# A change to a kernel

A Trainium2 kernel in raw Bass. Each change is traced through the code before it is run; then its result is given, and at the end why.

## The inputs

From the reference program:

~~~python
D_MODEL = 2048
BATCH = 1
SEQ = 256
DEPTH = 1
DEC_BATCH = 8
DEC_SEQ = 4
PAST_LEN = 1024
PAGE_SIZE = 128
A_HEADS = 8
A_DQK = 128
A_DV = 256
A_QK_W = A_HEADS * A_DQK
A_V_W = A_HEADS * A_DV
A_CHUNK = 64
GATE_CAP = 15.0
B_HEADS = 16
B_Q_LORA = 512
B_KV_LORA = 512
B_NOPE = 128
B_ROPE = 64
B_QK = B_NOPE + B_ROPE
B_V = 128
ROPE_THETA = 10000.0
Q_BLOCK = 128
ATTN_SCALE = B_QK ** -0.5
D_FF = 5632
CONV_W = 3
EPS = 1e-6
IN_SPLITS = (A_QK_W, A_QK_W, A_V_W, A_V_W, A_HEADS, A_HEADS, B_Q_LORA, B_KV_LORA, B_ROPE, D_MODEL, D_MODEL)
D_IN = sum(IN_SPLITS)
kernel_name = 'hybrid_mlstm_mla_convffn_step'
~~~

The reference program's inputs, by name, type and shape:

~~~text
x_prompt: float32 [1, 256, 2048]
x_sample: float32 [8, 4, 2048]
cache_kv_latent: float32 [1, 80, 128, 512]
cache_k_rope: float32 [1, 80, 128, 64]
state_mlstm_C: float32 [1, 8, 8, 128, 256]
state_mlstm_n: float32 [1, 8, 8, 128]
state_mlstm_m: float32 [1, 8, 8]
state_conv: float32 [1, 8, 2, 11264]
page_table: int32 [8, 8]
g_attn_norm: float32 [1, 2048]
w_in: float32 [1, 2048, 11344]
b_gates: float32 [1, 16]
g_q_a: float32 [1, 512]
w_uq: float32 [1, 512, 16, 192]
g_qk_nope_q: float32 [1, 128]
g_qk_rope_q: float32 [1, 32]
g_kv_a: float32 [1, 512]
w_uk: float32 [1, 512, 16, 128]
w_uv: float32 [1, 512, 16, 128]
g_qk_nope_k: float32 [1, 128]
g_qk_rope_k: float32 [1, 32]
g_mlstm_out: float32 [1, 2048]
w_branch_a: float32 [1, 2048, 2048]
w_branch_b: float32 [1, 2048, 2048]
w_out: float32 [1, 2048, 2048]
g_ffn_norm: float32 [1, 2048]
w_up: float32 [1, 2048, 11264]
w_conv: float32 [1, 3, 11264]
b_conv: float32 [1, 11264]
w_down: float32 [1, 5632, 2048]
~~~

## The kernel

This version passes the check below. Parts that the changes do not touch are left out, as marked.

~~~python
from contextlib import ExitStack
import math
import numpy as np
import concourse.bass as bass
from concourse import mybir
F32 = mybir.dt.float32
F32R = mybir.dt.float32r
I32 = mybir.dt.int32
ALU = mybir.AluOpType
ACT = mybir.ActivationFunctionType
AX = mybir.AxisListType
P = 128
D = 2048
KC = D // P
S_P, NB, S_S = 256, 8, 4
N_S = NB * S_S
T = S_P + N_S
# ... lines 18 to 22 left out
BH, QL, KVL, NOPE, ROPE, BV = 16, 512, 512, 128, 64, 128
LC = KVL // P
# ... lines 25 to 53 left out
def need(eng, sem, value):
    if isinstance(value, int) and value < 1:
        return
    eng.wait_ge(sem, value)
class Own:
    def __init__(self, sem):
        self.sem, self.count = sem, At(0)
# ... lines 61 to 124 left out
def build(nc, A, O):
    ctx = ExitStack()
    def sb(stack, name, shape, dt=F32):
        return stack.enter_context(nc.sbuf_tensor(name, shape, dt))
# ... lines 129 to 131 left out
    def sem(name):
        phase_sems.append(nc.alloc_semaphore(name=name))
        return phase_sems[-1]
# ... lines 135 to 149 left out
    with ctx:
        bank = [ctx.enter_context(nc.psum_tensor(f"bank{i}", [P, 512], F32)) for i in range(8)]
# ... lines 152 to 155 left out
        stage_at = nc.sbuf_base - 16 * KC * P
# ... lines 157 to 161 left out
        ARENA = nc.sbuf_base - 2 * XB - 2 * WB
        def arena(name, shape, at, dt=F32):
            assert at + 4 * math.prod(shape[1:]) <= 2 * XB + 2 * WB
            return nc.alloc_sbuf_tensor_at(name, shape, dt, offset=ARENA + at)
# ... lines 166 to 212 left out
        def split_lo(dve, n, width=P, kc=KC):
# ... lines 214 to 217 left out
            dve.tensor_tensor(lo, a, h.bitcast(F32), ALU.subtract).then_inc(w_lo, 1)
# ... lines 219 to 244 left out
        krr_at = nc.sbuf_base - 4 * 3 * 2 * ROPE
        rk_new = sb(kept, "rk_new", [P, BH])
        RAW, QD = 4, P // 4
        RC = P + QD
        raw = sb(kept, "raw", [P, RAW, 4 * RC])
        raw_at = nc.sbuf_base - 16 * RAW * RC
# ... lines 251 to 260 left out
        DEAD = nc.sbuf_base + 4 * BH * T
        uk_more = nc.alloc_sbuf_tensor_at("uk_more", [P, 16 * BLK], F32R, offset=DEAD)
        uk_more_f = nc.alloc_sbuf_tensor_at("uk_more_f", [P, 16 * BLK], F32, offset=DEAD)
        uk_x = nc.alloc_sbuf_tensor_at("uk_x", [P, 4, 2, XKEY], F32, offset=DEAD + 4 * 16 * BLK)
# ... lines 265 to 270 left out
        uk_all = nc.alloc_sbuf_tensor_at("uk_all", [P, 8 * KC * P // 2 + (2 * XB + 2 * WB) // 4], F32R, offset=STAGE)
# ... lines 272 to 274 left out
        uk_all_f = nc.alloc_sbuf_tensor_at("uk_all_f", [P, 8 * KC * P // 2 + (2 * XB + 2 * WB) // 4], F32, offset=STAGE)
# ... lines 276 to 313 left out
        def quadrant(g):
            return slice(g * QD, (g + 1) * QD)
# ... lines 316 to 325 left out
        uk_diff = lasting("uk_diff")
# ... lines 327 to 334 left out
        class Norm:
# ... lines 336 to 361 left out
            def vector(self, dve):
# ... lines 363 to 365 left out
                for c in range(self.n):
# ... lines 367 to 374 left out
                    if self.H is not None and c >= 1:
                        self.low(dve, c - 1)
                if self.H is not None:
                    self.low(dve, self.n - 1)
            def lo0(self):
                return self.h0
            def low(self, dve, c):
                dve.wait_ge(nm["hi"], self.h0 + c + 1)
                dve.tensor_tensor(self.L[:, c, :], self.buf["y"][:, c % 2, :], self.H[:, c, :].bitcast(F32), ALU.subtract).then_inc(nm["lo"], 1)
# ... lines 384 to 391 left out
        GW = 2 * BQK
        QCH, KCH, VCH = 0, BH // 2, BH // 2 + 4
        HB = BH // 2
        W0 = ROPE + 2 * AH
        h2 = ROPE // 2
        with ExitStack() as heads:
            x_reg = sb(heads, "x_reg", [P, 3 * D])
# ... lines 399 to 404 stand in the diff
            rb = sb(heads, "rb", [P, T])
            ssx = sb(heads, "ssx", [P, 6])
            rc = sb(heads, "rc", [P, T])
            gq = sb(heads, "gq", [P, 2])
            krg = sb(heads, "krg", [P, 3, W0])
            rot = sb(heads, "rot", [P, 4, 3, h2])
            xT_reg = sb(heads, "xT_reg", [P, KC * T])
            assert DEAD + 4 * (16 * BLK + 8 * XKEY) <= nc.sbuf_base - 4 * HB * T
            ckvT = sb(heads, "ckvT", [P, LC, T])
            c_tok = sb(heads, "c_tok", [P, 3, KVL])
# ... lines 415 to 420 left out
            sqkr = arena("sqkr", [P, T], 2 * XB + WB + 12288)
            ssrb = arena("ssrb", [P, S_P], 2 * XB + WB + 13440)
            kr2 = arena("kr2", [P, T], 2 * XB + WB + 14464)
# ... lines 424 to 429 stand in the diff
            sqq = x_reg[:, BH * T:BH * T + 4 * T].rearrange("p (s t) -> p s t", s=4)
            junk = KT[:].rearrange("p h s -> p (h s)")
            norm_t = rw[:].rearrange("p (t m) -> p t m", t=3)
# ... lines 433 to 436 left out
            hi_third = nc.alloc_sbuf_tensor_at("hi_third", [P, KC * P], F32R, offset=raw_at)
            first_hi = (ws["hi"][:, 0, :], ws["hi"][:, 1, :], hi_third[:])
            lo_third = nc.alloc_sbuf_tensor_at("lo_third", [P, KC * P], F32R, offset=stage_at + 8 * KC * P)
            first_lo = (ws["lo"][:, 0, :], ws["lo"][:, 1, :], lo_third[:])
            cqH, cqL = (nc.alloc_sbuf_tensor_at(x, [P, LC, T], F32R, offset=raw_at + i * 4 * LC * T)[:] for i, x in enumerate(("cqH", "cqL")))
# ... lines 442 to 467 left out
            c_done = sem("c_done")
            a_sum, a_rt, a_rc, a_n = (sem("a_" + x) for x in ("sum", "rt", "rc", "n"))
# ... lines 470 to 475 left out
            r_t, r_sq, r_sum, r_ss, ct_t, ct_ev = (
                sem("kr_" + x) for x in ("t", "sq", "sum", "ss", "ctt", "ctev"))
            k_mm, k_sq, k_smp, k_sum, k_add, k_rt, k_rc, k_new, k_nadd, k_nrt = (
# ... lines 479 to 484 stand in the diff
                sem("e_" + x) for x in ("s", "sc", "sm", "mx", "ex", "rc", "nm", "t", "tev", "o", "oev"))
            def slot_of(i):
                return (N0 + i) % 4
            def landed(eng, i):
                eng.wait_ge(c_land[slot_of(i)], 16 * (i // 4 + 1))
            def chunk_of(i, width):
                return stage[:, slot_of(i), 0:LC * width].rearrange("p (k m) -> p k m", k=LC)
            PAIRS = BH // 2
            def uq_part(which, p):
                return ws[which][:, (p + 1) % 2, 0:LC * GW].rearrange("p (k m) -> p k m", k=LC)
            with nc.Block() as blk:
                @blk.sync
                def _(sp):
                    sp.dma_start(cst[:, 0:NID], table_dram[:, 0:NID]).then_inc(id_in, 16)
                    sp.dma_start(x_tok[0:N_S, 2, :], A["x_sample"].rearrange("b s d -> (b s) d")).then_inc(x_in2, 16)
                    for t in range(2):
                        for h in range(2):
                            half = slice(h * D // 2, (h + 1) * D // 2)
# ... lines 503 to 525 left out
                    def read(i):
                        if i < KCH:
                            sp.wait_ge(uq_lo, i + 1)
                        elif i < VCH:
                            sp.wait_ge(u_t, 4 * (i - KCH) + 4)
                        else:
                            sp.wait_ge(v_mm, 2 * (i - VCH) + 2)
                    def chunk(i):
# ... lines 534 to 537 left out
                        view, c0, width = ((uq_v, i * GW, GW) if i < KCH else (uk_v, (i - KCH) * 512, 512) if i < VCH else
                                           (uv_v, (i - VCH) * 512, 512))
                        sp.dma_start(chunk_of(i, width), view[:, :, c0:c0 + width]).then_inc(c_land[slot_of(i)], 16)
# ... lines 541 to 549 left out
                    for i in range(7, VCH):
# ... lines 551 to 557 left out
                    for i in range(VCH, VCH + 4):
# ... lines 559 to 567 left out
                    read(VCH + 1)
# ... lines 569 to 572 left out
                    for p in range(PAIRS):
                        out(p)
                        if p == 2:
                            read(VCH + 2)
                            uk_again(0)
                            read(VCH + 3)
                            uk_again(1)
                @blk.tensor
                def _(pe):
# ... lines 582 to 589 left out
                    def turn_x(c):
                        chunk_ = slice(c * P, (c + 1) * P)
# ... lines 592 to 598 left out
                    def high_half(n, k):
# ... lines 600 to 604 left out
                        w_ = first_hi[n][:, k * P:(k + 1) * P]
                        pe.matmul(out_, w_, xnH[:, k, :], start=k == 0, stop=False)
                        return pe.matmul(out_, w_, xnL[:, k, :], start=False, stop=False)
# ... lines 608 to 637 left out
                    def queries(p):
                        w_, wl = uq_part("hi", p), uq_part("lo", p)
# ... lines 640 to 647 left out
                        for a in range(2):
# ... lines 649 to 653 left out
                            cols = slice(a * NOPE, (a + 1) * NOPE)
                            product(bank[(h + 1) % 4][:, 0:T], lambda k: w_[:, k, cols], lambda k: wl[:, k, cols]).then_inc(q_mm, 1)
# ... lines 656 to 658 left out
                        product(bank[4 + p % 2][:, 0:T], lambda k: w_[:, k, 2 * NOPE:], lambda k: wl[:, k, 2 * NOPE:]).then_inc(c_done, 1)
# ... lines 660 to 665 left out
                    def squares(p):
# ... lines 667 to 672 left out
                        for a in range(2):
                            h = 2 * p + a
                            g, j = h % 4, h // 4
                            at = slice(a * ROPE, (a + 1) * ROPE)
# ... lines 677 to 683 left out
                    for p in range(PAIRS):
# ... lines 685 to 694 left out
                    def keys(h):
                        landed(pe, KCH + h // 4)
# ... lines 697 to 700 left out
                        w_ = chunk_of(KCH + h // 4, 512)
                        for k in range(LC):
                            mm = pe.matmul(bank[1 - h % 2][:, 0:T], w_[:, k, h % 4 * P:(h % 4 + 1) * P], ckvT[:, k, :], start=k == 0, stop=k == LC - 1)
                        mm.then_inc(k_mm, 1)
                    def flip(h):
# ... lines 706 to 709 left out
                        w_ = chunk_of(KCH + h // 4, 512)
                        for k in range(LC):
                            tr = pe.transpose(bank[2 + h % 2][:, k * P:(k + 1) * P], w_[:, k, h % 4 * P:(h % 4 + 1) * P], ident)
# ... lines 713 to 734 left out
                    def latent_rows(t):
                        need(pe, ct_ev, t)
                        t0, n = TILES[t]
                        for k in range(LC):
                            tr = pe.transpose(bank[7][0:n, k * P:(k + 1) * P], ckvT[:, k, t0:t0 + n], ident)
                        tr.then_inc(ct_t, 1)
                    pe.wait_ge(a_n, 2 * LC)
                    for h in range(BH + 3):
                        if h < BH:
                            keys(h)
                        if h == 0:
                            turned(PAIRS - 1)
                            squares(PAIRS - 1)
                        if h == 1:
# ... lines 749 to 752 left out
                            pe.wait_ge(q_smp, 3 * PAIRS)
                            b = bank[5][:].rearrange("p (x a s) -> p x a s", a=2, s=N_S)
                            pe.matmul(bank[5][:], ones, smp.rearrange("p h s -> p (h s)"), start=True, stop=False)
                            for a in range(2):
                                at = slice(a * ROPE, (a + 1) * ROPE)
# ... lines 758 to 763 left out
                        if h == 2:
                            pe.wait_ge(s_ev, 1)
                            pe.wait_ge(q_t2, PAIRS)
# ... lines 767 to 770 left out
                            pe.wait_ge(q_rot, PAIRS)
# ... lines 772 to 793 left out
                    def new_keys():
                        pe.wait_ge(k_smp, BH)
                        need(pe, k_add, PAIRS - 1)
                        b = bank[4][0:N_S, 0:BH]
                        pe.matmul(b, sqkr[0:ROPE, S_P:T], ones[0:ROPE, 0:BH], start=True, stop=False)
                        for h in range(BH):
# ... lines 800 to 814 stand in the diff
                            h = 2 * p + a
                            if h < 2:
                                pe.wait_ge(u_ev, BH)
                            elif h < 4:
                                pe.wait_ge(k_add, PAIRS)
# ... lines 820 to 822 left out
                        for t, (c0, c1) in enumerate(((0, P), (P, 3 * P))):
# ... lines 824 to 826 left out
                            for a in range(2):
                                h = 2 * p + a
                                at = slice(a * ROPE, (a + 1) * ROPE)
# ... lines 830 to 840 left out
                    def values(h):
# ... lines 842 to 846 left out
                        cols = slice(h * BV, (h + 1) * BV)
                        pe.matmul(bank[7][:, 0:S_P], vv[:, 0, cols], pT[:, h % 2, 0:S_P], start=True, stop=False)
                        pe.matmul(bank[7][:, P:S_P], vv[:, 1, cols], pT[:, h % 2, S_P:], start=False, stop=True).then_inc(e_o, 1)
                    def step(p):
# ... lines 851 to 856 left out
                        if p + 2 < PAIRS:
# ... lines 858 to 867 left out
                    for p in range(PAIRS):
# ... lines 869 to 871 left out
                def _(act):
# ... lines 873 to 882 left out
                    for t in range(2):
                        for h in range(2):
                            half = slice(h * D // 2, (h + 1) * D // 2)
# ... lines 886 to 889 left out
                    def quarter_high(n, g):
# ... lines 891 to 894 left out
                        part = slice(g * 4 * P, (g + 1) * 4 * P)
# ... lines 896 to 910 left out
                    def uq_high(p):
                        landed(act, p)
                        act.wait_ge(w_done, 8 + min(p, 1))
                        need(act, c_done, p - 1)
                        w_ = chunk_of(p, GW).rearrange("p k (a e) -> p k a e", a=2)
                        h_ = uq_part("hi", p)
                        for k in range(LC):
                            act.activation(h_[:, k, 0:2 * NOPE].rearrange("p (a e) -> p a e", a=2), w_[:, k, :, 0:NOPE], ACT.Copy)
                        ins = act.activation(h_[:, :, 2 * NOPE:].rearrange("p k (a e) -> p k a e", a=2), w_[:, :, :, NOPE:], ACT.Copy)
                        ins.then_inc(uq_hi, 1)
                    def root(i, b):
                        act.wait_ge(a_sum, i + 1)
                        need(act, a_n, LC * i)
                        act.activation(rc[:], b[:, 0:T], ACT.Sqrt, scale=1.0 / QL, bias=eps).then_inc(a_rt, 1)
                    def small(m):
# ... lines 926 to 930 left out
                        dst = cqT if m < 4 else ckvT
# ... lines 932 to 937 left out
                    for n in range(4, 9):
# ... lines 939 to 944 left out
                        if n == 7:
                            act.wait_ge(a_n, LC)
# ... lines 947 to 953 left out
                    def queries(p):
# ... lines 955 to 961 left out
                        act.wait_ge(c_done, p + 1)
                        need(act, q_pm, p - 1)
                        need(act, q_c, p - 1)
                        act.activation(y[:, p % 2, :], bank[4 + p % 2][:, 0:T], ACT.Copy, scale=gq[:, 1:2]).then_inc(q_ra, 1)
                        act.activation(sqr[:, p % 2, :], bank[4 + p % 2][:, 0:T], ACT.Square).then_inc(q_rsq, 1)
                    for p in range(PAIRS):
# ... lines 968 to 973 stand in the diff
                            act.wait_ge(kg_z, 1)
                            kg = bank[6][:, 0:3 * W0].rearrange("p (t e) -> p t e", t=3)
                            act.activation(krg[:, 0:2, :], kg[:, 0:2, :], ACT.Copy).then_inc(kg_ev, 1)
# ... lines 977 to 994 left out
                            act.activation(qlat[:, k, :, 4 * j:4 * j + 4, :], q_, ACT.Copy).then_inc(u_h, 1)
                    def absorbed(j):
                        act.wait_ge(u_q, j + 1)
# ... lines 998 to 1003 stand in the diff
                        act.activation(c_tok[0:n, t, :], bank[7][0:n, :], ACT.Copy).then_inc(ct_ev, 1)
                    for h in range(BH):
                        keys(h)
                        if h == 0:
                            act.wait_ge(q_ind, PAIRS)
# ... lines 1009 to 1028 left out
                        if h >= 6 and h % 4 == 2:
                            absorbed(h // 4 - 1)
                        if h >= 4 and h % 2 == 0:
# ... lines 1032 to 1037 stand in the diff
                        key_root(i)
                    act.wait_ge(k_nadd, 1)
                    act.activation(rk_new[0:N_S], rk_new[0:N_S], ACT.Sqrt, scale=1.0 / BQK, bias=eps[0:N_S]).then_inc(k_nrt, 1)
                    act.wait_ge(xH_out, 16)
                    def values_of(g, t):
                        act.wait_ge(v_mm, 2 * g + t + 1)
# ... lines 1044 to 1064 left out
                    exps(0)
                    exps(1)
                    scaled(0)
# ... lines 1068 to 1075 stand in the diff
                        if p + 1 < PAIRS:
                            exps(2 * p + 2)
                            exps(2 * p + 3)
# ... lines 1079 to 1085 left out
                def _(pool):
                    pool.wait_ge(w_landed[1], 16)
                    for g in range(4):
                        part = slice(g * 4 * P, (g + 1) * 4 * P)
# ... lines 1090 to 1092 left out
                    for p in range(PAIRS):
# ... lines 1094 to 1099 left out
                    pool.wait_ge(c_done, PAIRS)
# ... lines 1101 to 1103 left out
                    for m, g in enumerate((2, 0, 1)):
# ... lines 1105 to 1108 left out
                        pool.tensor_tensor(t1, b12, b11, ALU.subtract).then_inc(uk_diff, 1)
                        pool.tensor_tensor(t3, b22, b12, ALU.subtract).then_inc(uk_diff, 1)
                        pool.wait_ge(uk_diff, 4 * m + 1)
                        pool.tensor_tensor(t2, b22, t1, ALU.subtract).then_inc(uk_diff, 1)
                        pool.wait_ge(uk_diff, 4 * m + 3)
                        pool.tensor_tensor(t4, b21, t2, ALU.subtract).then_inc(uk_diff, 1)
                @blk.vector
                def _(dve):
                    dve.memset(rows[:], 0.0).then_inc(rows_zero, 1)
                    dve.memset(ssx[:], 1.0).then_inc(x_one, 1)
                    for q in (slice(N_S, 2 * N_S), slice(2 * N_S, P)):
# ... lines 1120 to 1135 left out
                    for c in range(KC):
                        dve.wait_ge(x_H, c + 1)
                        dve.scalar_tensor_tensor(xnL[:, c, :], bank[4 + c % 4][:, 0:T], vec[:, G_ATTN + c:G_ATTN + c + 1], xnH[:, c, :].bitcast(F32),
                                                 ALU.mult, ALU.subtract).then_inc(x_L, 1)
                    for n in range(3):
                        dve.wait_ge(x_wh[n], 3)
                        dve.wait_ge(w_hi, n + 1)
                        dve.tensor_tensor(first_lo[n], stage[:, n, :], first_hi[n].bitcast(F32), ALU.subtract).then_inc(w_lo, 1)
                    dve.scalar_tensor_tensor(gq[:, 0:1], vec[:, G_NQ:G_NQ + 1], SCALE, vec[:, G_NK:G_NK + 1], ALU.mult, ALU.mult).then_inc(q_g, 1)
                    dve.scalar_tensor_tensor(gq[:, 1:2], vec[:, G_RQ:G_RQ + 1], SCALE, vec[:, G_RK:G_RK + 1], ALU.mult, ALU.mult).then_inc(q_g, 1)
                    def latent(i, dst, gain):
# ... lines 1147 to 1149 left out
                        for c in range(LC):
                            dve.scalar_tensor_tensor(dst[:, c, :], dst[:, c, :], vec[:, gain + c:gain + c + 1], rc[:], ALU.mult, ALU.mult).then_inc(a_n, 1)
                    def uq_low(p):
                        dve.wait_ge(uq_hi, p + 1)
                        w_ = chunk_of(p, GW).rearrange("p k (a e) -> p k a e", a=2)
                        h_, l_ = uq_part("hi", p), uq_part("lo", p)
                        for k in range(LC):
                            dve.tensor_tensor(l_[:, k, 0:2 * NOPE].rearrange("p (a e) -> p a e", a=2), w_[:, k, :, 0:NOPE],
                                              h_[:, k, 0:2 * NOPE].rearrange("p (a e) -> p a e", a=2).bitcast(F32), ALU.subtract)
                        dve.tensor_tensor(l_[:, :, 2 * NOPE:].rearrange("p k (a e) -> p k a e", a=2), w_[:, :, :, NOPE:],
                                          h_[:, :, 2 * NOPE:].rearrange("p k (a e) -> p k a e", a=2).bitcast(F32), ALU.subtract).then_inc(uq_lo, 1)
                    dve.wait_ge(w_done, 2)
                    for n in range(3, 9):
# ... lines 1163 to 1165 left out
                        if n == 7:
                            dve.wait_ge(cq_hi, 1)
                            dve.tensor_tensor(cqL, cqT[:], cqH.bitcast(F32), ALU.subtract).then_inc(cq_lo, 1)
# ... lines 1169 to 1181 left out
                    def key_rope():
# ... lines 1183 to 1187 left out
                        dve.tensor_tensor(krr[:, :, 0:h2], rot[:, 0], rot[:, 1], ALU.subtract).then_inc(kg_r, 1)
# ... lines 1189 to 1192 left out
                    latent(1, ckvT, G_KVA)
                    key_rope()
                    for p in range(PAIRS):
# ... lines 1196 to 1201 stand in the diff
                    dve.tensor_tensor(smp, qT[:, :, S_P:], smr[:], ALU.mult).then_inc(m_q, 1)
                    sr_ = smr[0:ROPE].rearrange("p (x a) s -> p x a s", a=2)
                    qs_ = qrS[:].rearrange("p (x a) s -> p x a s", a=2)
# ... lines 1205 to 1217 left out
                        dve.tensor_tensor(rkb[:, 2 * i:2 * i + 2, :], bank[4 + i % 2][:].rearrange("p (a s) -> p a s", a=2),
                                          ssrb[:].unsqueeze(1).broadcast_to([P, 2, S_P]), ALU.add).then_inc(k_add, 1)
                    def key_inverse(i):
# ... lines 1221 to 1229 stand in the diff
                            dve.wait_ge(r_sum, 1)
                            dve.tensor_copy(ssrb[:], bank[5][:, 0:S_P]).then_inc(r_ss, 1)
                            dve.wait_ge(r_ss, 1)
                        if h == 6:
                            dve.wait_ge(qd_z, 1)
                            dve.wait_ge(qd_hi, 1)
                            dve.tensor_tensor(qLZ[0:ROPE], bank[7][0:ROPE, :].rearrange("p (b q) -> p b q", b=NB),
                                              qHH[0:ROPE].bitcast(F32), ALU.subtract).then_inc(qd_lo, 1)
# ... lines 1238 to 1244 left out
                    key_inverse(PAIRS - 3)
# ... lines 1246 to 1267 left out
                        dve.wait_ge(e_ex, 2 * h + 2)
                        dve.reciprocal(sums[:, h % 4, :], sums[:, h % 4, :]).then_inc(e_rc, 1)
                    for h in range(2):
# ... lines 1271 to 1276 stand in the diff
                        soft(h)
# ... lines 1278 to 1283 stand in the diff
                    for g, op in early:
                        dve.tensor_copy(uk_key(g, op, 0), uk_source(g, op)).then_inc(uk_eh, 1)
                    for n, (g, op) in enumerate(early):
                        dve.wait_ge(uk_eh, n + 1)
                        dve.tensor_tensor(uk_key(g, op, 1), uk_source(g, op), uk_key(g, op, 0).bitcast(F32), ALU.subtract).then_inc(uk_el, 1)
# ... lines 1289 to 1294 left out
        with ExitStack() as ph:
# ... lines 1296 to 1314 left out
            def key_part(g, s):
                return slice(HH, HH + XKEY) if g == 0 and s == 0 else slice(0, uk_width(g))
            def query_part(s):
                return slice(0, HH) if s == 0 else slice(XKEY, XKEY + HH)
# ... lines 1319 to 1326 left out
            uv_lat = nc.alloc_sbuf_tensor_at("uv_lat", [P, KC * P], F32, offset=nc.sbuf_base)
# ... lines 1328 to 1330 left out
            assert nc.sbuf_base == DEAD
            sb(ph, "room", [P, 16 * BLK + 8 * XKEY])
            vals = nc.alloc_sbuf_tensor_at("vals", [P, 4, KVL], F32, offset=DEAD + 4 * 16 * BLK)
            q_raw = nc.alloc_sbuf_tensor_at("q_raw", [P, LC, HQ], F32, offset=STAGE + 4 * AT_END)
            q_sum = nc.alloc_sbuf_tensor_at("q_sum", [P, 4, 2, HH], F32, offset=STAGE + 4 * (AT_END + 2 * P))
            cnT = nc.alloc_sbuf_tensor_at("cnT", [P, LC, N_S], F32, offset=STAGE + 4 * (AT_END + 4 * P))
            krrS = nc.alloc_sbuf_tensor_at("krrS", [P, P], F32R, offset=STAGE + 4 * (AT_END + 5 * P))
# ... lines 1338 to 1345 left out
            mxw = nc.alloc_sbuf_tensor_at("mxw", [HQ, P], F32, offset=krr_at)
# ... lines 1347 to 1352 left out
            psums = nc.alloc_sbuf_tensor_at("psums", [P, 2, HQ], F32, offset=krr_at + 4 * P)
# ... lines 1354 to 1376 left out
            first_half, second_half = slice(0, KC * P // 2), slice(KC * P // 2, KC * P)
# ... lines 1378 to 1412 left out
            with nc.Block() as blk:
# ... lines 1414 to 1499 left out
                def _(pe):
# ... lines 1501 to 1603 left out
                    def values(b, j0, j1, last=False):
# ... lines 1605 to 1608 left out
                        for j in range(j0, j1):
                            if j == NPG:
                                for x in range(2):
                                    half, cols = slice(x * HQ, (x + 1) * HQ), slice(x * 2 * P, (x + 1) * 2 * P)
# ... lines 1613 to 1619 left out
                            half = slice(j % 2 * HQ, (j % 2 + 1) * HQ)
# ... lines 1621 to 1711 left out
                def _(act):
# ... lines 1713 to 1757 left out
                    def query_high(b):
                        s = b.mod(2)
                        act.wait_ge(q_tmp, b.of(1, 1))
                        act.activation(uk_query(s, slice(0, 2), 0), q_raw[:, :, 0:HH].rearrange("p (o c) w -> p o c w", o=2), ACT.Copy).then_inc(q_hi, 1)
                        act.activation(uk_query(s, slice(2, 3), 0), q_raw[:, 2:, HH:].unsqueeze(1), ACT.Copy).then_inc(q_hi, 1)
                    def query_sum_high(b):
                        s = b.mod(2)
                        act.wait_ge(q_add, b.of(4, 4))
                        act.activation(uk_query(s, slice(3, 7), 0), q_sum[:], ACT.Copy).then_inc(q_hi, 1)
# ... lines 1767 to 1896 left out
                def _(pool):
                    def sums(b, i, n):
# ... lines 1899 to 1905 left out
                        out, x, y, how = ((latents(S1), a21, a22, ALU.add), (latents(S2), latents(S1), a11, ALU.subtract),
                                          (a21, a11, a21, ALU.subtract), (latents(S4), a12, latents(S2), ALU.subtract))[n]
                        pool.tensor_tensor(out, x, y, how).then_inc(f_sum4, 1)
                    def low(b, i, op):
# ... lines 1910 to 1913 left out
                        pool.tensor_tensor(lat[:, op, 1, :], latents(op), lat[:, op, 0, :].bitcast(F32), ALU.subtract).then_inc(a_lo, 1)
                    def query_sums(b):
# ... lines 1916 to 1918 left out
                        for n, (out, x, y) in enumerate(((t1, q12, q11), (t2, q22, t1), (t4, q21, t2), (t3, q22, q12))):
                            need(pool, q_add, b.of(4, n))
                            pool.tensor_tensor(out, x, y, ALU.subtract).then_inc(q_add, 1)
                    def query_low(b, parts):
                        s = b.mod(2)
                        for n, (ops, x) in list(enumerate(((slice(0, 2), q_raw[:, :, 0:HH].rearrange("p (o c) w -> p o c w", o=2)),
                                                           (slice(2, 3), q_raw[:, 2:, HH:].unsqueeze(1)), (slice(3, 7), q_sum[:]))))[parts]:
                            pool.wait_ge(q_hi, b.of(3, n + 1))
                            need(pool, q_part, b.of(3, n))
                            ins = pool.tensor_tensor(uk_query(s, ops, 1), x, uk_query(s, ops, 0).bitcast(F32), ALU.subtract)
                            ins.then_inc(q_part, 1)
                    def batch(b, post, last):
                        for i in range(PR):
                            end_ = last and i == PR - 1
                            if not (b.i is None and b.c == 0 and i == 0):
                                for op in (S1, S4, A22):
                                    low(b, i, op)
# ... lines 1936 to 1938 left out
                            if not end_:
# ... lines 1940 to 1944 left out
                                low(b, i + 1, A11)
                                low(b, i + 1, A12)
# ... lines 1947 to 1949 left out
                                low(b, i + 1, S2)
                                low(b, i + 1, S3)
                            if i == 1 and not last:
                                pool.wait_ge(a_lo, b.of(7 * PR, 7 * (i + 1) + 4))
                                query_low(b + 1, slice(0, 3))
                                pool.wait_ge(q_part, (b + 1).of(3, 3))
                    pool.memset(krrS[:].bitcast(F32), 0.0).then_inc(f_kz, 1)
                    query_low(At(0), slice(0, 2))
                    query_sums(At(0))
                    query_low(At(0), slice(2, 3))
# ... lines 1960 to 1969 left out
                def _(dve):
# ... lines 1971 to 2020 left out
                    def rope_low(b, i):
# ... lines 2022 to 2024 left out
                        low = rope[ROPE:]
                        dve.tensor_tensor(low, latT[ROPE:, :, KVL:], low.bitcast(F32), ALU.subtract).then_inc(f_rl, 1)
# ... lines 2027 to 2057 left out
                    def less(b):
# ... lines 2059 to 2061 left out
                        dve.tensor_tensor(sc[:, a, 0:NPG, :], sc[:, a, 0:NPG, :], mb.unsqueeze(1).broadcast_to([P, NPG, HQ]), ALU.subtract).then_inc(f_sub, 1)
                        dve.tensor_tensor(sc[0:N_S, a, NPG, :], sc[0:N_S, a, NPG, :], mb[0:N_S], ALU.subtract).then_inc(f_sub, 1)
# ... lines 2064 to 2084 left out
                    def uk_low(n, x):
# ... lines 2086 to 2089 left out
                        dve.tensor_tensor(uk_key(g, op, 1), uk_source(g, op), uk_key(g, op, 0).bitcast(F32), ALU.subtract).then_inc(uk_lo, 1)
# ... lines 2091 to 2157 left out
                    def gates(j):
# ... lines 2159 to 2191 left out
                        if j == 4:
# ... lines 2193 to 2196 left out
                            dve.tensor_tensor(dif[:, 0:3, :], nb_[:, 0:3, :], M[:, 0], ALU.subtract)
                            dve.tensor_tensor(dif[:, 3:5, :], ga[:, 0:2, :], M[:, 1, 0:1, :].broadcast_to([P, 2, AH]), ALU.subtract)
                            dve.tensor_tensor(dif[0:N_S, 5, :], ga[0:N_S, 2, :], M[0:N_S, 1, 2, :], ALU.subtract)
                            dve.tensor_tensor(dif[0:N_S, 6, :], m0s[:], M[0:N_S, 0, 2, :], ALU.subtract)
                            dve.tensor_tensor(m_out[:, 0, :], M[:, 1, 0, :], nb_[:, 3, :], ALU.subtract)
                            dve.tensor_tensor(m_out[:, 1, :], M[:, 1, 2, :], nb_[:, 4, :], ALU.subtract)
                            dve.tensor_tensor(dif[0:N_S, 7, :], m0s[:], M[0:N_S, 1, 2, :], ALU.subtract).then_inc(g_cp, 1)
# ... lines 2204 to 2216 left out
                    def first_sum(n):
                        a11, a12, a21, a22 = latents(A11), latents(A12), latents(S3), latents(A22)
                        out_, x, y_, how = ((latents(S1), a21, a22, ALU.add), (latents(S2), latents(S1), a11, ALU.subtract),
                                            (a21, a11, a21, ALU.subtract), (latents(S4), a12, latents(S2), ALU.subtract))[n]
# ... lines 2221 to 2223 left out
                    def first_low(op):
                        dve.wait_ge(a_hi, op + 1)
                        dve.tensor_tensor(lat[:, op, 1, :], latents(op), lat[:, op, 0, :].bitcast(F32), ALU.subtract).then_inc(a_lo, 1)
# ... lines 2227 to 2245 left out
                    low = krrS[ROPE:, 0:N_S]
                    dve.tensor_tensor(low, bM[ROPE:, 0:N_S], low.bitcast(F32), ALU.subtract).then_inc(f_neg, 1)
# ... lines 2248 to 2288 left out
        rin = nc.alloc_sbuf_tensor_at("rin", [P, 2 * FC, 32], F32, offset=(nc.sbuf_usable_end - 4 * 2 * FC * 32) // 32 * 32)
# ... lines 2290 to 2293 left out
        late = nc.sbuf_base - 4 * (KC - GATES) * T
        assert 8 * T + 48 * P <= 4 * (KC - GATES) * T
        DVE_ = DV + 1
        with ExitStack() as ph:
            qT_ = nc.alloc_sbuf_tensor_at("qT_m", [P, 2, T], F32, offset=late)
            kT_ = nc.alloc_sbuf_tensor_at("kT_m", [P, 2, 3 * P], F32, offset=late + 8 * T)
            vT_ = nc.alloc_sbuf_tensor_at("vT_m", [P, 2, 3 * P], F32, offset=late + 8 * T + 24 * P)
# ... lines 2301 to 2365 left out
            def heads_tensor(pe):
                def step(h, j):
# ... lines 2368 to 2412 left out
                    if j >= 4:
# ... lines 2414 to 2420 left out
                        for g in range(4):
                            at = slice(g * N_S, (g + 1) * N_S)
# ... lines 2423 to 2532 left out
            def heads_vector(dve):
                def step(h, j):
# ... lines 2535 to 2577 left out
                    if j == 3:
# ... lines 2579 to 2584 left out
                        for c in range(2):
                            dve.wait_ge(H["H"], h.of(2, c + 1))
                            at = bass.ds(h.of(2, c), 1)
                            dve.tensor_tensor(haL[:, at, :].rearrange("p o t -> p (o t)"), yh[:, c, :],
                                              haH[:, at, :].rearrange("p o t -> p (o t)").bitcast(F32), ALU.subtract).then_inc(H["L"], 1)
# ... lines 2590 to 2631 left out
        hbL = nc.alloc_sbuf_tensor_at("hbL", [P, BH, T], F32R, offset=nc.sbuf_base - 4 * BH * T)
# ... lines 2633 to 2720 left out
        def branch_vector(dve):
            for i in range(GATES):
                n = At(N_A + GATES + i)
                split_lo(dve, n + 1)
                for j, (p, q0, q1) in enumerate(HB_PIECES):
                    if p == i:
                        dve.wait_ge(hb_h, j + 1)
                        dve.tensor_tensor(hbL[:, q0:q1, :], hb[:, q0:q1, :], hbH[:, q0:q1, :].bitcast(F32), ALU.subtract).then_inc(hb_l, 1)
# ... lines 2729 to 2738 left out
            def low(q):
                dve.wait_ge(b_h, q.of(1, 1))
                dve.tensor_tensor(chunk(haL, q), chunk(hT, q), chunk(haH, q).bitcast(F32), ALU.subtract).then_inc(b_l, 1)
            def pair_b(c):
                for m in range(4):
# ... lines 2744 to 2751 left out
                    elif m or c.c or c.i is not None:
                        low(c + (m // 2 - 1))
            b_bodies(dve, pair_b)
            low(At(KC - 1))
# ... lines 2756 to 2766 left out
        cv = nc.alloc_sbuf_tensor_at("cv", [P, 2 * FC, RW], F32, offset=CV_TOP)
# ... lines 2768 to 2773 left out
        sqs = nc.alloc_sbuf_tensor_at("sqs", [P, 3, T], F32, offset=nc.sbuf_base - 16 * EXT)
# ... lines 2775 to 2778 left out
        assert nc.sbuf_base <= CV_TOP
# ... lines 2780 to 2826 left out
        with nc.Block() as blk:
            @blk.sync
            def _(sp):
                heads_sync(sp)
                branch_sync(sp)
                def x_quadrants(c):
                    for q in range(4):
                        part = slice(c * P + 32 * q, c * P + 32 * q + 32)
# ... lines 2835 to 2865 left out
                for t, s in ((0, y_last), (1, y_mid), (2, y_last)):
                    n = TILES[t][1]
                    cols = slice((KC - 2) * P, KC * P)
# ... lines 2869 to 2934 left out
            def _(act):
# ... lines 2936 to 2954 left out
                for g in range(2):
# ... lines 2956 to 2974 left out
                    def y_rows(c, a):
                        places = [bass.ds(c.of(P, a * P + 32 * q), 32) for q in range(4)]
                        act.wait_ge(y_t[a], c.div(2, 1))
                        for q, cols in enumerate(places):
                            at = slice(32 * q, 32 * q + 32)
# ... lines 2980 to 3031 left out
            def _(dve):
# ... lines 3033 to 3045 left out
                def low(c):
                    dve.wait_ge(n_H, c + 1)
                    dve.scalar_tensor_tensor(xnL[:, c, :], hT[:, c, :], vec[:, G_FFN + c:G_FFN + c + 1], xnH[:, c, :].bitcast(F32),
                                             ALU.mult, ALU.subtract).then_inc(n_L, 1)
                def rows(i):
                    dve.wait_ge(rin_in, 16 * 12)
                    part = slice(i * CQ, (i + 1) * CQ)
                    dve.transpose(cv[:, part].rearrange("p k r -> p (k r)"), rin[:, part].rearrange("p k j -> p (k j)")).then_inc(r_ev, 1)
                for c in range(KC):
# ... lines 3055 to 3057 left out
                    if c:
                        low(c - 1)
# ... lines 3060 to 3062 left out
                low(KC - 1)
# ... lines 3064 to 3068 left out
                for g in range(2):
                    def up(j, beyond=False):
                        for m in range(4):
# ... lines 3072 to 3088 left out
                            if m % 2:
# ... lines 3090 to 3098 left out
                                dve.tensor_tensor(act_chunk(j + a, beyond, haL, axL), a32[:, a, :],
                                                  act_chunk(j + a, beyond, haH, axH).bitcast(F32), ALU.subtract).then_inc(u_L, 1)
                    up_bodies(dve, up)
                    def down(c):
                        for m in range(4):
# ... lines 3104 to 3117 left out
                            if g and c.i is None and c.c == 0 and m < 2:
                                dve.wait_ge(u_new, 4 * GRP)
                                for i in (2 * m, 2 * m + 1):
                                    part = slice(i * CQ, (i + 1) * CQ)
# ... lines 3122 to 3148 left out
~~~

## The check

Each version is built for the chip and then run in the instruction-level simulator with its race detector on. The run must end, and the outputs must be finite and agree with the reference within bounds. A version can fail by a data race, a semaphore race, a deadlock, NaN or inf, wrong values, a read of memory that it has not written, or a refusal by the build. The simulator fills memory that was never written with NaN and refuses most reads of bytes that still belong to an earlier tile. The race detector takes semaphore waits and drains, with what follows from them, as order. Queue order serves between TensorE's matmuls and transposes, except in the row-tile case below; on another engine it does not order a compute instruction's write after an earlier compute instruction's read, whatever the distance. It also counts as data races, when nothing orders them, two engines on one PSUM bank and 32-partition quadrant, reads included; two matmuls from different row tiles of one tiling mode into one bank and quadrant; and two Pool instructions in which different Q7 cores both read or both write the same 16 partitions, the cores being counted from each operand's start partition. A wait on an engine's compute instruction covers its earlier compute instructions. Most reads of SBUF or PSUM bytes last written under another tensor's name are refused, padding included.

## Change 1, to the kernel above

~~~diff
--- before.py
+++ after.py
@@ -399,6 +399,7 @@
             cp = sb(heads, "cp", [P, table2.shape[1]])
             rows = sb(heads, "gain_rows", [60, P])
             cqT = sb(heads, "cqT", [P, LC, T])
+            CQ_AT = nc.sbuf_base - 4 * LC * T
             zkr = sb(heads, "zkr", [W0, T])
             y = sb(heads, "y_x", [P, 2, T])
             rw = sb(heads, "rw", [P, 3 * P])
@@ -424,6 +425,18 @@
             rq = sb(heads, "rq", [P, 2, BH])
             mx = sb(heads, "mx_p", [P, 4, 2])
             sums = sb(heads, "sums_p", [P, 4, 2])
+            cH = sb(heads, "cH", [P, LC, T], F32R)
+            cL = sb(heads, "cL", [P, LC, T], F32R)
+            uv_top = sb(heads, "uv_top", [P, 3, 512], F32R)
+            uv_low = nc.alloc_sbuf_tensor_at("uv_low", [P, 4, KC * P], F32R, offset=stage_at)
+            uv_room = nc.alloc_sbuf_tensor_at("uv_room", [P, LC, 512], F32R, offset=raw_at)
+            uv_tail = nc.alloc_sbuf_tensor_at("uv_tail", [P, 512], F32R, offset=CQ_AT + 2048)[:]
+            def uv_hi(g, k):
+                if g == 0:
+                    return uv_room[:, k, :]
+                return uv_top[:, k, :] if k < 3 else uv_tail
+            def uv_lo(g, k):
+                return uv_low[:, slot_of(VCH + g), k * 512:(k + 1) * 512]
             t2_, s_sb = rb, rc[:, 0:S_P]
             x_tok = x_reg[:].rearrange("p (t d) -> p t d", t=3)
             qT = x_reg[:, 0:BH * T].rearrange("p (h t) -> p h t", h=BH)
@@ -479,6 +492,7 @@
                 sem("k_" + x) for x in ("mm", "sq", "smp", "sum", "add", "rt", "rc", "new", "nadd", "nrt"))
             u_t, u_ev, u_q, u_ab, u_abt, u_h = (sem("uk_" + x) for x in ("t", "ev", "q", "ab", "abt", "h"))
             v_mm, v_ev = sem("vv_mm"), sem("vv_ev")
+            c_hi, c_lo, uv_h, uv_l = (sem(x) for x in ("c_hi", "c_lo", "uv_h", "uv_l"))
             uk_eh, uk_el = sem("uk_eh"), sem("uk_el")
             qd_mm, qd_z, qd_hi, qd_lo = (sem("qd_" + x) for x in ("mm", "z", "hi", "lo"))
             e_s, e_sc, e_sm, e_mx, e_ex, e_rc, e_nm, e_t, e_tev, e_o, e_oev = (
@@ -800,15 +814,18 @@
                             mm = pe.matmul(b[:, h:h + 1], sqkS[:, h, :], ones[:, 0:1], start=False, stop=h == BH - 1)
                         mm.then_inc(k_new, 1)
                     def values_of(g, t):
-                        landed(pe, VCH + g)
+                        pe.wait_ge(c_lo, 1)
+                        pe.wait_ge(uv_l, g + 1)
                         u = 2 * g + t
                         if u < 2:
                             pe.wait_ge(k_sq, BH - u)
                         else:
                             pe.wait_ge(v_ev, u - 1)
-                        w_ = chunk_of(VCH + g, 512)
+                        tok = slice(t * P, (t + 1) * P)
                         for k in range(LC):
-                            mm = pe.matmul(bank[t][:], ckvT[:, k, t * P:(t + 1) * P], w_[:, k, :], start=k == 0, stop=k == LC - 1)
+                            pe.matmul(bank[t][:], cH[:, k, tok], uv_hi(g, k), start=k == 0, stop=False)
+                            pe.matmul(bank[t][:], cH[:, k, tok], uv_lo(g, k), start=False, stop=False)
+                            mm = pe.matmul(bank[t][:], cL[:, k, tok], uv_hi(g, k), start=False, stop=k == LC - 1)
                         mm.then_inc(v_mm, 1)
                     def scores(p):
                         for a in range(2):
@@ -968,6 +985,9 @@
                         queries(p)
                         if p + 2 < PAIRS:
                             uq_high(p + 2)
+                        if p == 3:
+                            act.wait_ge(a_n, 2 * LC)
+                            act.activation(cH[:], ckvT[:], ACT.Copy).then_inc(c_hi, 1)
                         if p == 0:
                             root(1, bank[5])
                             act.wait_ge(kg_t, 1)
@@ -998,6 +1018,17 @@
                         need(act, u_abt, j - 1)
                         act.activation(ab[:, j % 2, :].rearrange("p (m q i) -> p q m i", q=4, m=LC),
                                        bank[6][:].rearrange("p (q m i) -> p q m i", q=4, m=LC), ACT.Copy).then_inc(u_ab, 1)
+                    def uv_high(g):
+                        landed(act, VCH + g)
+                        if g == 0:
+                            act.wait_ge(c_done, PAIRS)
+                        need(act, v_mm, 2 * g if g > 1 else 0)
+                        w_ = chunk_of(VCH + g, 512)
+                        if g == 0:
+                            act.activation(uv_room[:], w_, ACT.Copy).then_inc(uv_h, 1)
+                            return
+                        act.activation(uv_top[:], w_[:, 0:3, :], ACT.Copy)
+                        act.activation(uv_tail, w_[:, 3, :], ACT.Copy).then_inc(uv_h, 1)
                     def latent_rows(t):
                         n = TILES[t][1]
                         act.wait_ge(ct_t, t + 1)
@@ -1032,6 +1063,8 @@
                             key_root(h // 2 - 2)
                         if h >= 8 and h % 4 == 0:
                             high_part(h // 4 - 2)
+                        if h in (7, 11):
+                            uv_high(h // 4 - 1)
                     high_part(2)
                     absorbed(3)
                     for i in range(PAIRS - 2, PAIRS):
@@ -1068,8 +1101,11 @@
                     scaled(1)
                     values_of(1, 0)
                     values_of(1, 1)
+                    uv_high(2)
                     for p in range(PAIRS):
                         turned_p(2 * p)
+                        if p == 2:
+                            uv_high(3)
                         if p:
                             out(2 * p - 1)
                         turned_p(2 * p + 1)
@@ -1196,6 +1232,9 @@
                         rotated(p)
                         if p + 3 < PAIRS:
                             uq_low(p + 3)
+                        if p == 5:
+                            dve.wait_ge(c_hi, 1)
+                            dve.tensor_tensor(cL[:], ckvT[:], cH[:].bitcast(F32), ALU.subtract).then_inc(c_lo, 1)
                     dve.wait_ge(m_rt, 1)
                     dve.reciprocal(smr[:], smr[:]).then_inc(m_rc, 1)
                     dve.wait_ge(m_rc, 1)
@@ -1221,9 +1260,20 @@
                         dve.wait_ge(k_rt, i + 1)
                         x_ = rkb[:, 2 * i:2 * i + 2, :]
                         dve.reciprocal(x_, x_).then_inc(k_rc, 1)
+                    def uv_lower(g):
+                        dve.wait_ge(uv_h, g + 1)
+                        w_ = chunk_of(VCH + g, 512)
+                        low = uv_low[:, slot_of(VCH + g), :].rearrange("p (k m) -> p k m", k=LC)
+                        if g == 0:
+                            dve.tensor_tensor(low, w_, uv_room[:].bitcast(F32), ALU.subtract).then_inc(uv_l, 1)
+                            return
+                        dve.tensor_tensor(low[:, 0:3, :], w_[:, 0:3, :], uv_top[:].bitcast(F32), ALU.subtract)
+                        dve.tensor_tensor(low[:, 3, :], w_[:, 3, :], uv_tail.bitcast(F32), ALU.subtract).then_inc(uv_l, 1)
                     for h in range(BH + 3):
                         if 2 <= h < BH + 2:
                             flipped(h - 2)
+                        if h in (9, 13):
+                            uv_lower((h - 9) // 4)
                         if h == 3:
                             dve.wait_ge(s_rt, 2)
                             dve.reciprocal(rq[:], rq[:]).then_inc(s_rc, 1)
@@ -1271,6 +1321,7 @@
                         soft(h)
                     norm_(0)
                     norm_(1)
+                    uv_lower(2)
                     key_inverse(PAIRS - 2)
                     key_inverse(PAIRS - 1)
                     for h in range(2, BH, 2):
@@ -1278,6 +1329,8 @@
                         soft(h + 1)
                         norm_(h)
                         norm_(h + 1)
+                        if h == 4:
+                            uv_lower(3)
                     early = ((0, T2), (0, T3), (0, T4), (2, T1), (2, T2))
                     dve.wait_ge(uk_diff, 8)
                     dve.wait_ge(e_sc, BH)
~~~

### Trace

1. The hunks, in order.
 - `CQ_AT` records the start of `cqT`.
 - New tiles `cH`, `cL` (4608 bytes each) and `uv_top` (6144). Overlays: `uv_low` on `stage`, `uv_room` on `raw`, `uv_tail` inside `cqT`. Helpers `uv_hi`, `uv_lo`.
 - Semaphores `c_hi`, `c_lo`, `uv_h`, `uv_l`.
 - PE `values_of`: waits on `c_lo` and `uv_l` in place of `landed`, and three matmuls per k into bank t.
 - ACT: `cH` at p == 3; `uv_high(g)` at h = 7 and 11, after `values_of(1, 1)`, and at p == 2 of the last loop.
 - DVE: `cL` at p == 5; `uv_lower(g)` at h = 9 and 13, after `norm_(1)`, and at h == 4 of the last loop.

2. Shapes and bytes. `stage_at = nc.sbuf_base - 16 * KC * P` gives 32768 bytes, which is `uv_low`'s [4, 2048] fp32. A 512-wide chunk is 4·512 = 2048 words, one whole slot, so `uv_lo(g, k)` at k*512 matches the layout of `chunk_of`. `uv_room` needs 8192 bytes, and `raw` has 16·4·160 = 10240. `uv_tail` takes bytes 2048..4096 of the 4608 in `cqT`. All overlays stay inside. The growth of the stack is 15360 bytes. The total cannot be formed, since several allocations are left out.

3. Is `cH` read from finished data? ACT waits `a_n` >= 8. `latent` adds LC = 4 each time, so 8 means `latent(1, ckvT, G_KVA)` has finished. DVE reaches that latent before its pair loop, with `root(1, bank[5])` at ACT p == 0, ahead of p == 3. DVE then waits `c_hi` at p == 5 and writes `cL`. PE waits `c_lo`, which through `c_hi` covers `cH` also. No later write to `ckvT` is printed. Closed by `pe.wait_ge(c_lo, 1)`.

4. Chunk 12, g = 0. ACT waits `landed(act, 12)` and `c_done` >= 8, then writes `uv_room`. The old contents, `cqH` and `cqL`, are operands of PE's query products, the last of which increments `c_done` to 8, so that overwrite is ordered. DVE waits `uv_h` >= 1 and writes `uv_low` in place over the chunk: `low` and `w_` name the same words element for element. The read is under `stage`, the name the DMA wrote, and PE later reads under `uv_low`, the name DVE wrote. The DMA write is ordered before DVE by ACT's `landed` followed by `uv_h`. Another user of `raw` in this phase would be in left-out lines; none is printed.

5. Chunk 13, g = 1. ACT writes `uv_top` and `uv_tail`; only the second write increments, and a wait on it covers the first. The last old readers of these bytes of `cqT` are the high and low splits. DVE's `cq_lo` feeds the queries on PE, and ACT already waited for `c_done` 8 at g = 0. DVE does two subtractions on disjoint parts and increments `uv_l` on the last. PE waits `uv_l` >= 2.

6. Reuse at g = 2 and 3. `need(act, v_mm, 2 * g if g > 1 else 0)` waits 4 and then 6, meaning both token tiles of the previous group are finished on PE. DVE's own reads of `uv_top` came before `uv_l`, which PE waited for, so that one wait orders both readers. For g = 1 no wait is needed, as `uv_top` has no earlier use and g = 0 used `uv_room`.

7. Slot reuse by DMA. Could `uk_again` overwrite `uv_low` while PE reads it? `read(VCH + 2)` waits `v_mm` >= 6 and `read(VCH + 3)` waits 8, which come after the matmuls on `uv_lo`. The ACT and DVE reads of that slot precede `uv_l`, so they precede `v_mm`. The removed `landed(pe, VCH + g)` is replaced through ACT's wait.

8. Could the new waits close a cycle in the key loop? Chunk 12 reuses chunk 8's slot, and `read(8)` wants `u_t` >= 4, the flips of heads 0 to 3. ACT reaches `uv_high(0)` after `keys(7)`, and DVE handles `flipped(h - 2)` with its own wait only at h = 9, with heads 0..7 flipped by then. Flips 0 to 3 therefore need nothing from DVE after h = 9. Chunk 13 wants `u_t` >= 8; ACT waits at h = 11 and DVE at h = 13, the same distance. ACT's `key_root(3)` at h = 10 concerns heads 6 and 7, well behind DVE's 13. PE's exact flip offset is left out.

9. The late waits. DVE's `uv_lower(2)` needs ACT past `scaled(1)` and `values_of(1, 1)`. DVE has already done `norm_(0)` and `norm_(1)`, and PE's group 1 needs `uv_l` 2, given at h = 13, so ACT gets there. `key_inverse(6)` and `(7)` come after and serve heads 12..15, which ACT does not need yet. DVE's `uv_lower(3)` follows `norm_(5)` and waits for ACT at p == 2 after `turned_p(4)`. Heads 4 and 5 are normalised by then. ACT also needs `v_mm` 6, whose PE side asks only `uv_l` 3 and `v_ev` 4, both earlier. The place of groups 2 and 3 in `step` is left out; nothing printed puts them behind `soft(6)`.

10. PSUM and values. Each bank t gets start on the first matmul at k = 0 and stop on the `cL` product at k = 3. The Trainium skill's PSUM page says the first matmul clears the written bits and the rest add, so the sum is hi·hi + hi·lo + lo·hi over four k. Banks and their waits, `k_sq` and `v_ev`, are unchanged. The dropped lo·lo term is second order. Operands are F32R on both sides, with fp32 views for the subtractions, as the kernel's other splits are formed.

11. `uv_tail` against the early keys. The `DEAD` regions pass over part of the heads area and may include `cqT`. The printed `early` writes come after `dve.wait_ge(e_sc, BH)`, a point after the last scores. PE must have made the values of group 3 for heads 12..15 near then; the exact PE order is left out, but `uk_again(1)` already asks `v_mm` 8 at p == 2.

12. Weighing. No certain fault appears. The riskiest access is the in-place `uv_low` write over a slot that DMA fills, closed by `landed(act, VCH + g)` with `uv_h` before it and `v_mm` after. What remains uncertain is the space total, other users of `raw` and `cqT`, and the order inside `step`. The forecast is a pass.

Verdict before the run: it passes the check (chance of passing: 70 in 100).

### Result

The version failed with a data race.

~~~text
RaceCondition: Single-core race (core 0)
WRITE(uk_more_f_51) without proper synchronization with prior op READ(uv_tail_66) which is PE instruction #1129, but this WRITE is only synchronized with PE instructions through #1103.
Prior Instruction I-1750 :  PE Matmult out=[dt.float32@bank0_set:[[512, 128], [1, 512]]] in=[dt.float32r@uv_tail_66_set:[[512, 128], [1, 512]], dt.float32r@cL_set+864:[[1152, 128], [1, 128]]] start_tensor_calc=False stop_tensor_calc=True tile_size=(128, 128) tile_position=(0, 0)  update:S[vv_mm]++1
Current Instruction I-2764 :  PL TensorTensor wait:S[uk_diff]>=3 out=[dt.float32@uk_more_f_51_set+2304:[[6144, 128], [1, 768]]] in=[dt.float32@stage_set+4608:[[8192, 128], [768, 2], [1, 384]], dt.float32@uk_more_f_51_set+768:[[6144, 128], [1, 768]]] op=AluOpType.subtract  update:S[uk_diff]++1
~~~

## Trying a fix

The Pool write (current, I-2764) is `t4` at m == 0, the only subtraction that waits `uk_diff` for 3. It fills words 2304 to 3071 of `uk_more_f`, laid over the heads from `DEAD`. The prior PE read (I-1750) is the last matmul of `values_of` with t == 0: `cL_set+864` is 3 * 288. Its operand `uv_tail`, put by change 1 into `cqT`, overlaps that write. Pool is ordered only through PE #1103, the read is #1129; likely its waits cover an earlier group. Step 11 weighed only the later `early` copies. Pool must wait for every reader, that is `v_mm` at 8. The wait is put before `t1`, since the other differences may share these bytes. Likely `raw` is refilled later, so moving the tail there is less safe.

~~~diff
--- before.py
+++ after.py
@@ -1143,4 +1143,5 @@
                         b11, b12, b21, b22 = r[:, 0:2, 0], r[:, 0:2, 1], r[:, 2:4, 0], r[:, 2:4, 1]
                         t1, t2, t3, t4 = (uk_difference(g, n) for n in range(4))
+                        pool.wait_ge(v_mm, 8)
                         pool.tensor_tensor(t1, b12, b11, ALU.subtract).then_inc(uk_diff, 1)
                         pool.tensor_tensor(t3, b22, b12, ALU.subtract).then_inc(uk_diff, 1)
~~~

`v_mm` reaches 8 after both token tiles of group 3, so every matmul on `uv_tail`, and through `uv_l` and `uv_h` the DVE reads and ACT writes, precedes the Pool differences. The DVE wait for `uk_diff` 8 follows `uv_lower(3)`, so no printed wait closes a cycle. A left-out wait on `uk_diff` could still do so. A later user of `raw` against `uv_room`, hidden by the first race, is the other risk. A pass is more likely than not. Chance of passing: 77 in 100.

The patched version passed the check.

The run confirms that Pool needed a later release, and `pool.wait_ge(v_mm, 8)` cures the fault; the patched version was not run on a chip. It does not prove that the other differences cross the tail, that Pool's earlier waits cover an earlier group, or that `raw` is refilled: these rest on left-out lines. The patch gives up running Pool's differences beside the value products. Giving the tail its own room beside `uv_top` is another place to mend, at 2048 bytes more; whether the space allows it rests on left-out allocations.

## Why change 1 failed

Tensors placed by offset can share bytes whatever their names, so a writer needs order after the earlier reads and writes of the bytes it overwrites. Before the change, the readers of the tail's bytes in `cqT` ended by `c_done` 8, for which Pool waits. ACT's `uv_high` starts a second life after that same count. A chip is exposed too: the Trainium skill's architecture page calls unsynchronised access to the same memory a real hazard. Pool may spoil value weights. If Pool runs early enough, ACT's later tail writes may also spoil the saved differences; the message shows only the first.

The trace in hindsight. Step 11 stood on the spot and closed it with the wrong writer. It said the `DEAD` regions "may include `cqT`", then tested only DVE's `early` writes behind `dve.wait_ge(e_sc, BH)`. Pool's writes were never visited, although `pool.wait_ge(c_done, PAIRS)` and the `uk_diff` subtractions are printed.

Step 5 falls short in its reach: it listed the old readers of `cqT` and treated their end as making the bytes free. It did not ask which later tenant already relied on that.

The printed assert `DEAD + 4 * (16 * BLK + 8 * XKEY) <= nc.sbuf_base - 4 * HB * T`, placed after `xT_reg`, hints that the area is laid over the heads tiles below. Step 2's check that overlays stay inside `cqT` says nothing about other tensors on those bytes. Its sum of 15360 bytes is right.

Step 4's "none is printed" is false, since `hi_third` is allocated at `raw_at`; the patched version keeps `uv_room` there and passes, so that was not the fault. Step 12 named the in-place `uv_low` write as the riskiest access, where the fault was in `uv_tail`.

To carry over. When a change puts a new buffer inside a dead tile, list every other tensor laid over those bytes by offset, and check each engine that writes them against the new last reader, not only the old one. Check the new buffer's own writes against those tensors' readers and writers too.
